# A change to a kernel

A Trainium2 kernel in raw Bass. Each change is traced through the code before it is run; then its result is given, and at the end why.

## The inputs

From the reference program:

~~~python
D_MODEL = 1024
BATCH = 1
SEQ = 512
DEPTH = 2
N_MIXERS = 2
N_NSA_LAYERS = (DEPTH + 1) // 2
N_RG_LAYERS = DEPTH // 2
EPS = 1e-6
NSA_HEADS = 16
NSA_GROUPS = 4
NSA_HPG = NSA_HEADS // NSA_GROUPS
HEAD_DIM = 64
CMP_STRIDE = 16
CMP_BLOCK = 2 * CMP_STRIDE
CMP_HIDDEN = 256
SEL_BLOCK = 64
SEL_TOP_N = 8
WINDOW = 512
Q_BLOCK = 128
N_BRANCH = 3
Q_DIM = NSA_HEADS * HEAD_DIM
KV_DIM = NSA_GROUPS * HEAD_DIM
NSA_IN = Q_DIM + 6 * KV_DIM + N_BRANCH * NSA_HEADS
RNN_WIDTH = 1408
RNN_BLOCKS = 16
RNN_BLOCK_W = RNN_WIDTH // RNN_BLOCKS
CONV_WIDTH = 4
RG_C = 8.0
FFN_HIDDEN = ((8 * D_MODEL // 3 + 255) // 256) * 256
N_ATTN_LAYERS = (DEPTH + 1) // 2
N_RWKV_LAYERS = DEPTH // 2
DA_HEADS = 8
DA_HEAD_DIM = D_MODEL // (2 * DA_HEADS)
DA_QBLOCK = 128
RMS_EPS = 1e-5
RW_HEAD = 64
RW_HEADS = D_MODEL // RW_HEAD
RW_DECAY_LORA = max(32, int(round(1.8 * D_MODEL ** 0.5 / 32)) * 32)
RW_AAA_LORA = max(32, int(round(1.8 * D_MODEL ** 0.5 / 32)) * 32)
RW_GN_EPS = 64e-5
def setup_inputs(seed=0):
    out = dict(first_inputs(seed))
    for name, value in second_inputs(seed + 1).items():
        if name != "x":
            out[name + "_2"] = value
    return out
def setup_inputs(seed=0):
    import zlib
    import numpy as np
    out = dict(_drawn_inputs(seed))
    spreads = {}
    factors = {'nsa_cmp_pos': 3.14,
     'nsa_q_gain': 5.862,
     'nsa_k_gain': 5.378,
     'rg_b_a': 8.0,
     'rg_b_x': 8.0,
     'attn_subln_g_2': 6.655,
     'rw_w1_2': 8.0,
     'rw_w2_2': 8.0,
     'rw_a0_2': 5.053,
     'rw_k_k_2': 7.627,
     'rw_k_a_2': 5.778,
     'rw_lnx_g_2': 21.73,
     'rw_lnx_b_2': 25.229,
     'moe_rg_b_2': 4.776,
     'moe_re_b_2': 6.945}
    for name, (base, spread) in spreads.items():
        noise = np.random.default_rng([zlib.crc32(name.encode()), seed]).standard_normal(out[name].shape)
        drawn = base * np.exp(spread * noise) if base else spread * noise
        out[name] = __import__('jax').numpy.asarray(drawn.astype(out[name].dtype))
    for name, factor in factors.items():
        out[name] = (out[name] * factor).astype(out[name].dtype)
    return out
~~~

## The kernel

This version passes the check below. Parts that the changes do not touch are left out, as marked.

~~~python
import math
from contextlib import ExitStack
import concourse.bass as bass
from concourse import mybir
F32 = mybir.dt.float32
F32R = mybir.dt.float32r
BF16 = mybir.dt.bfloat16
I32 = mybir.dt.int32
U32 = mybir.dt.uint32
P = 128
SEQ = 512
D = 1024
KD = D // P
TC = SEQ // P
HD = 64
# ... lines 16 to 28 left out
        self.eng, self.sem, self.n, self.base = eng, sem, 0, None
    def link(self, ins):
        self.n += 1
        ins.then_inc(self.sem, 1)
        self.eng.wait_ge(self.sem, self.n if self.base is None else self.base + self.n)
        return ins
    def round(self, it, links):
        self.start, self.links = self.n, links
        self.base = it * links
# ... lines 38 to 41 left out
        self.base = None
# ... lines 43 to 63 left out
    def __init__(self, B, name, st, kt, cols, loads, tile=None):
# ... lines 65 to 68 left out
        for dst, src in self.loads:
            sp.dma_start(dst, src).then_inc(self.loaded, 16)
def dense(B, name, n, tiles, kt, kp, width, loads, x, act_body=None, dve_body=None, unrolled=False, xhi=None, xlo=None, is_split=False, pool_body=None, dve_head=None, norm=None, early=None, sp_tail=None, slots=None):
    nc, ACT, ALU = B.nc, B.ACT, B.ALU
    with ExitStack() as st:
# ... lines 74 to 82 left out
        ps = st.enter_context(nc.psum_tensor(name + "_ps", [P, 2 * tiles, SEQ], F32))
# ... lines 84 to 88 left out
        halves = (slice(0, kt // 2), slice(kt // 2, kt))
# ... lines 90 to 168 left out
        def _(dve):
# ... lines 170 to 172 left out
            def body(i, slot, r):
                if is_first(i):
                    src = early.w if early else slots[0]
# ... lines 176 to 207 left out
    def __init__(self, B, name, st, gain, layer, part, scaled, rstd, summed_early=False):
        nc = B.nc
        self.summed_early = summed_early
        self.B, self.gain, self.layer, self.part, self.t, self.rstd = B, gain, layer, part, scaled, rstd
        self.coef = st.enter_context(nc.sbuf_tensor(name + "_coef", [P, KD], F32))
        self.ps = st.enter_context(nc.psum_tensor(name + "_ps", [P, SEQ], F32))
# ... lines 214 to 216 left out
        B = self.B
# ... lines 218 to 220 left out
        B = self.B
# ... lines 222 to 226 left out
        B = self.B
# ... lines 228 to 230 left out
        B = self.B
# ... lines 232 to 234 left out
        B, ALU = self.B, self.B.ALU
        B.nc.vector.scalar_tensor_tensor(out=self.coef[:], in0=B.modT[:, self.layer, self.part + 1], scalar=1.0,
                                         in1=B.cols(self.gain, self.layer * KD, KD), op0=ALU.add, op1=ALU.mult).then_inc(self.coef_ready, 1)
# ... lines 238 to 244 left out
        B, ALU = self.B, self.B.ALU
        B.nc.vector.scalar_tensor_tensor(out=self.t[:, k], in0=B.xT[:, k], scalar=self.coef[:, k:k + 1], in1=self.rstd,
                                         op0=ALU.mult, op1=ALU.mult).then_inc(self.scaled, 1)
    def remainder(self, k, xlo, xhi):
        B, ALU = self.B, self.B.ALU
        return B.nc.vector.scalar_tensor_tensor(out=xlo, in0=self.t[:, k], scalar=B.modT[:, self.layer, self.part, k:k + 1],
                                                in1=xhi.bitcast(F32), op0=ALU.add, op1=ALU.subtract)
def constants(B, norm, early):
    nc, A = B.nc, B.A
    ACT, ALU = B.ACT, B.ALU
    with ExitStack() as st:
        ps = st.enter_context(nc.psum_tensor("c_ps", [P, 7, 512], F32))
# ... lines 257 to 264 left out
        x_loaded, v_loaded = B.sem("x_loaded"), B.sem("v_loaded")
        B.cmp_mask = st.enter_context(nc.sbuf_tensor("c_cmp_mask", [P, TC, 32], F32))
        B.router_loaded = nc.alloc_semaphore("router_loaded")
        B.y_dram = nc.dram_tensor("expert_rows", (MAXB * BLK, D), F32, kind="Internal").ap()
        pool_chain, turned, taken, masks_zero = B.sem("c_pool_chain"), B.sem("c_turned"), B.sem("c_taken"), B.sem("c_masks_zero")
        block = st.enter_context(nc.Block())
        B.vec = {}
# ... lines 272 to 328 left out
        def _(pool):
            chain = Chain(pool, pool_chain)
            chain.link(nc.gpsimd.memset(B.ident[:], 0.0))
            chain.link(nc.gpsimd.affine_select(out=B.ident[:], in_=B.ident[:], compare_op=ALU.not_equal, fill=1.0,
                                               base=0, pattern=[[-1, P]], channel_multiplier=1))
# ... lines 334 to 337 left out
            chain.link(nc.gpsimd.affine_select(out=B.causal[:], in_=B.causal[:], compare_op=ALU.is_ge, fill=NEG,
                                               base=0, pattern=[[-1, P]], channel_multiplier=1))
            chain.link(nc.gpsimd.affine_select(out=B.cmp_mask[:], in_=B.cmp_mask[:], compare_op=ALU.is_ge, fill=NEG,
                                               base=-31, pattern=[[P, TC], [-16, 32]], channel_multiplier=1))
# ... lines 342 to 344 left out
            for h in range(2):
                chain.link(nc.gpsimd.affine_select(out=B.half_in[64 * h:64 * h + 64], in_=B.half_in[64 * h:64 * h + 64],
                                        compare_op=ALU.not_equal, fill=1.0 / HD, base=h,
                                        pattern=[[2, 12], [-1, 24]], channel_multiplier=0))
            chain.link(nc.gpsimd.affine_select(out=B.half_out[:], in_=B.half_out[:], compare_op=ALU.not_equal, fill=1.0,
                                               base=0, pattern=[[-2, 12], [-1, 2], [0, 64]], channel_multiplier=1))
# ... lines 351 to 387 left out
def add_mixed(B, layer, part, tiles=2):
# ... lines 389 to 396 left out
    nc, A, ACT, ALU = B.nc, B.A, B.ACT, B.ALU
# ... lines 398 to 434 left out
def nsa(B):
    nc, A, ACT, ALU = B.nc, B.A, B.ACT, B.ALU
    w_in = A["nsa_w_in"][0].rearrange("(k p) n -> p k n", p=P)
    NC = SEQ // 16 - 1
# ... lines 439 to 447 left out
    with ExitStack() as st:
# ... lines 449 to 463 left out
        sel = x_scope.enter_context(nc.sbuf_tensor("cp_sel", [P, 2, 2, HD], F32))
# ... lines 465 to 477 left out
        with ExitStack() as s2:
# ... lines 479 to 487 left out
            dup = s2.enter_context(nc.sbuf_tensor("cp_dup", [P, 4, SEQ], F32))
# ... lines 489 to 635 left out
            def _(dve):
                chain = Chain(dve, chain_sem)
                def build_rows(v):
# ... lines 639 to 647 left out
                    for s in range(16):
                        src = dup[:, :, 2 * s:2 * s + 16 * (NC - 1) + 1:16]
# ... lines 650 to 701 left out
def nsa_attention(B, projT, kz, kcz, vnat, vcz, gates, ohi, olo, early):
    nc, A, ACT, ALU = B.nc, B.A, B.ACT, B.ALU
    X = mybir.AxisListType.X
    UNITS = [(it, i, b) for it in range(8) for i in range(TC) for b in range(2)]
    U = len(UNITS)
# ... lines 707 to 709 left out
    with ExitStack() as st:
        sb = lambda name, shape, dt=F32: st.enter_context(nc.sbuf_tensor("na_" + name, shape, dt))
# ... lines 712 to 742 left out
        def _(pe):
# ... lines 744 to 771 left out
            def value(u):
                it, i, b = UNITS[u]
                for h in range(2):
                    pe.wait_ge(taken[h], u + 1)
                if it and u % 8 == 0:
                    pe.wait_ge(out_taken, it)
                for c in range(i + 1):
                    for h in range(2):
                        last = nc.tensor.matmul(psO[h * HD:(h + 1) * HD, i * P:(i + 1) * P], vnat[:, c, it // 4 + 2 * b, h * HD:(h + 1) * HD],
                                                probT[:, u % 2, h, c * P:(c + 1) * P], start=(u % 8 == 0), stop=(u % 8 == 7 and c == i))
                last.then_inc(valued, 1)
# ... lines 783 to 945 left out
    nc, A, ACT, ALU = B.nc, B.A, B.ACT, B.ALU
# ... lines 947 to 998 left out
            def link(k, ins):
                ins.then_inc(conv_chain, 1)
                dve.wait_ge(conv_chain, i * 4 + (k + 2))
# ... lines 1002 to 1149 left out
        self.B, self.gain, self.bias, self.layer = B, gain, bias, layer
# ... lines 1151 to 1154 left out
        B, nc = self.B, self.B.nc
# ... lines 1156 to 1163 left out
        B, nc, ACT = self.B, self.B.nc, self.B.ACT
# ... lines 1165 to 1168 left out
        B, nc, ACT = self.B, self.B.nc, self.B.ACT
# ... lines 1170 to 1176 left out
        B, nc, ALU = self.B, self.B.nc, self.B.ALU
# ... lines 1178 to 1181 left out
        B, nc, ALU = self.B, self.B.nc, self.B.ALU
# ... lines 1183 to 1188 left out
def diff_attention(B):
    nc, A, ACT, ALU = B.nc, B.A, B.ACT, B.ALU
# ... lines 1191 to 1194 left out
    N = KD * TC
    LAST = TC - 1
    with ExitStack() as st:
# ... lines 1198 to 1201 left out
        with ExitStack() as s2:
# ... lines 1203 to 1235 left out
            def _(pe):
# ... lines 1237 to 1263 left out
                def value(u):
                    n, i = u // TC, u % TC
                    pe.wait_ge(taken, u + 1)
                    if i == 0:
                        pe.wait_ge(v_taken, n + 1)
                        if n:
                            pe.wait_ge(o_taken, n)
                    for c in range(i + 1):
                        last = nc.tensor.matmul(psO[:, i], diffT[:, u % 2, c * P:(c + 1) * P], vnat[:, n % 2, c], start=(c == 0), stop=(c == i))
                    last.then_inc(valued, 1)
# ... lines 1274 to 1424 left out
GROUPS, EPG = 4, 8
# ... lines 1426 to 1430 left out
def norm_moe(B, layer, gain, bias):
    nc, A, ACT, ALU = B.nc, B.A, B.ACT, B.ALU
    N = f"moe{layer}_"
# ... lines 1434 to 1437 left out
    with ExitStack() as st:
        sb = lambda s, name, shape, dt=F32: s.enter_context(nc.sbuf_tensor(N + name, shape, dt))
# ... lines 1440 to 1443 left out
        with ExitStack() as s2:
# ... lines 1445 to 1452 left out
            before = sb(s2, "before", [P, P])
            g4 = sb(s2, "g4", [P, 3, TC, GROUPS])
            g1 = sb(s2, "g1", [P, 10, TC])
            sel = sb(s2, "sel", [P, TC, GROUPS, EPG])
# ... lines 1457 to 1478 left out
            ps = s2.enter_context(nc.psum_tensor(N + "ps", [P, 8, 512], F32))
# ... lines 1480 to 1492 left out
            gu_done, silu_done, h_ready, h_turned, h_taken, down_done, y_taken = (B.sem(N + s) for s in (
# ... lines 1494 to 1521 left out
            def _(pool):
# ... lines 1523 to 1526 left out
                chain.link(nc.gpsimd.affine_select(out=before[:], in_=before[:], compare_op=ALU.is_ge, fill=1.0, base=0,
                                                   pattern=[[-1, P]], channel_multiplier=1))
# ... lines 1529 to 1546 left out
            def _(pe):
# ... lines 1548 to 1589 left out
                def expert_block(b, s):
                    pe.wait_ge(b_taken, (b + 1) * 2)
                    for k in range(KD):
                        cols = wgu[:, s, k].rearrange("p (g q n) -> p q g n", g=2, q=2)
# ... lines 1594 to 1797 left out
        sb = lambda name, shape: st.enter_context(nc.sbuf_tensor(N + "e_" + name, shape, F32))
# ... lines 1799 to 1801 left out
        ps = st.enter_context(nc.psum_tensor(N + "e_ps", [P, 8, 512], F32))
# ... lines 1803 to 1807 left out
        one = lambda T, c: T[:, c:c + 1]
# ... lines 1809 to 1881 left out
CH = 64
NCH = SEQ // CH
DECAY = math.exp(-0.5)
def rwkv_operands(B, AR, K, Bt, Vn, bonus, scale, l_dram, xt_dram, x_dram):
    nc, A, ACT, ALU = B.nc, B.A, B.ACT, B.ALU
    At, R, S = AR[:, 0], AR[:, 1], AR[:, 1]
    KEY, REC, VAL = 0, 1, 2
    MU = {"a": 4, "w": 3, KEY: 1, REC: 0, VAL: 2}
    WHICH = {KEY: 1, REC: 0, VAL: 2}
# ... lines 1891 to 1893 left out
    with ExitStack() as st:
        sb = lambda s, name, shape, dt=F32: s.enter_context(nc.sbuf_tensor("ro_" + name, shape, dt))
# ... lines 1896 to 1916 left out
        ps = st.enter_context(nc.psum_tensor("ro_ps", [P, 8, SEQ], F32))
# ... lines 1918 to 1922 left out
        shifted, mixed, ring_read, activated, out_done, out_taken = (B.sem("ro_" + x) for x in (
# ... lines 1924 to 1934 left out
        PQ = KD // 2
# ... lines 1936 to 1941 left out
        def _(sp):
# ... lines 1943 to 1946 left out
            for s in range(STEPS):
                if s >= 2:
                    sp.wait_ge(w_split, s - 1)
                src = A["rw_w_rkv_2"][0, WHICH[s // KD]].rearrange("(k p) n -> p k n", p=P)
                sp.dma_start(w[:, s % 2], src[:, :, (s % KD) * P:(s % KD + 1) * P]).then_inc(w_loaded[s % 2], 16)
                if s == 2 * KD + 5:
                    sp.wait_ge(bonus_ready, 1)
                    for h in range(2):
                        for c in range(2):
                            sp.dma_start(bonus[h * HD:(h + 1) * HD, :, c], kn[c * CH:(c + 1) * CH, :, h]).then_inc(bonus_moved, 16)
                    sp.wait_ge(l_act, 4)
                    sp.wait_ge(l_dve, 4)
                    sp.dma_start(l_dram[0].rearrange("p c m t -> p (c m t)"), Lst).then_inc(l_stored[0], 16)
# ... lines 1960 to 1966 left out
            sp.dma_start(l_dram[1].rearrange("p c m t -> p (c m t)"), Lst).then_inc(l_stored[1], 16)
# ... lines 1968 to 1974 left out
        def _(pe):
# ... lines 1976 to 1984 left out
            def outs(u):
                for q, (weights, hid) in enumerate(((a2, hid_a), (w2, hid_w))):
# ... lines 1987 to 1989 left out
                    nc.tensor.matmul(psO[:, q], weights[:, u * P:(u + 1) * P], hid[:], start=True, stop=True).then_inc(out_done, 1)
# ... lines 1991 to 2076 left out
        def _(act):
# ... lines 2078 to 2091 left out
            def take_outs(u):
                for q, (out, bias) in enumerate(((Bt, "rw_a0_2"), (S, "rw_w0_2"))):
                    act.wait_ge(out_done, 2 * u + q + 1)
                    nc.scalar.activation(out[:, u], psO[:, q], ACT.Sigmoid, bias=B.cols(bias, u, 1)).then_inc(out_taken, 1)
# ... lines 2096 to 2105 left out
            def take_values(u):
                act.wait_ge(v_turned, u + 1)
                nc.scalar.activation(Vn[:, u], psV[:, u % 2], ACT.Copy).then_inc(v_taken, 1)
# ... lines 2109 to 2160 left out
        def _(pool):
            for k in range(KD):
                pool.wait_ge(norm.normed, k + 1)
                nc.gpsimd.tensor_scalar(xx[:, k, 0:1], B.xT[:, k, 0:1], -1.0, None, ALU.mult)
                nc.gpsimd.tensor_tensor(xx[:, k, 1:], B.xT[:, k, 0:SEQ - 1], B.xT[:, k, 1:], ALU.subtract).then_inc(shifted, 1)
            for u in range(KD):
                pool.wait_ge(exped, u + 1)
                nc.gpsimd.tensor_tensor(Bt[:, u], Bt[:, u], e[:, u % 2, 1], ALU.mult).then_inc(b_decayed, 1)
                pool.wait_ge(bonused, u + 1)
                nc.gpsimd.tensor_tensor(K[:, u], K[:, u], e[:, u % 2, 1], ALU.mult).then_inc(decayed, 1)
        @block.vector
        def _(dve):
# ... lines 2173 to 2182 left out
                nc.vector.scalar_tensor_tensor(out=ring[:, n % 3], in0=xx[:, k], scalar=B.cols("rw_mu_2", which * KD + k, 1), in1=B.xT[:, k],
                                               op0=ALU.mult, op1=ALU.add).then_inc(mixed, 1)
            def split_weights(s):
                dve.wait_ge(w_hi_done, s + 1)
                nc.vector.tensor_tensor(wlo[:, s % 2], w[:, s % 2], whi[:, s % 2].bitcast(F32), ALU.subtract).then_inc(w_split, 1)
            def split_tiles(q):
                for k in range(KD + 1):
# ... lines 2190 to 2193 left out
                    if k:
                        n = ORDER.index(q) * KD + k - 1
                        dve.wait_ge(x_hi_done, q * KD + k)
                        nc.vector.tensor_tensor(xlo[:, k - 1], ring[:, n % 3], xhi[:, k - 1].bitcast(F32), ALU.subtract).then_inc(x_split, 1)
            def take_key(u):
                dve.wait_ge(step_done, u + 1)
                nc.vector.tensor_scalar(At[:, u], proj[:, u % 2], B.cols("rw_k_k_2", u, 1), None, ALU.mult).then_inc(keyed, 1)
                dve.wait_ge(out_taken, 2 * u + 1)
                link(nc.vector.tensor_scalar(t[:, u % 2], Bt[:, u], B.cols("rw_k_a_2", u, 1), one_less[:, u:u + 1], ALU.mult, ALU.add))
                nc.vector.tensor_tensor(K[:, u], proj[:, u % 2], t[:, u % 2], ALU.mult).then_inc(k_taken, 1)
            def decay(u):
# ... lines 2205 to 2211 left out
                nc.vector.tensor_tensor(d[:, u % 2, 1], run, S[:, u], ALU.subtract).then_inc(differed, 1)
            def take_receptance(u):
# ... lines 2214 to 2220 left out
                nc.vector.tensor_tensor(R[:, u], proj[:, u % 2], e[:, u % 2, 0], ALU.mult).then_inc(r_taken, 1)
# ... lines 2222 to 2236 left out
            for s in range(STEPS):
# ... lines 2238 to 2240 left out
                if q == KEY:
                    take_key(u)
                    if u == KD - 1:
                        dve.wait_ge(out_done, 2 * KD)
# ... lines 2245 to 2280 left out
def rwkv(B):
    nc, A, ACT, ALU = B.nc, B.A, B.ACT, B.ALU
    w_o = A["rw_w_o_2"][0].rearrange("(k p) n -> p k n", p=P)
    with ExitStack() as st:
        sb = lambda s, name, shape, dt=F32: s.enter_context(nc.sbuf_tensor("rw_" + name, shape, dt))
        pb = lambda s, name, shape: s.enter_context(nc.psum_tensor("rw_" + name, shape, F32))
        AR = sb(st, "AR", [P, 2, KD, SEQ])
        K = sb(st, "K", [P, KD, SEQ])
        Bt = sb(st, "B", [P, KD, SEQ])
        Vn = sb(st, "Vn", [P, KD, NCH, HD])
        mixed, R = AR[:, 0], AR[:, 1]
        At = mixed
        bonus = sb(st, "bonus", [P, KD, 2, NCH // 2])
        scale = sb(st, "scale", [P, KD, NCH])
        l_dram = [nc.dram_tensor(f"wkv_l{g}", (P, NCH, KD // 2, CH), F32, kind="Internal").ap() for g in range(2)]
# ... lines 2296 to 2299 left out
        mixed_g = sb(st, "mixed_g", [P, KD, SEQ])
# ... lines 2301 to 2312 left out
def rwkv_result(B, AR, K, Vn, bonus, mixed_g, g_w1, ohi, olo, early):
    nc, A, ACT, ALU = B.nc, B.A, B.ACT, B.ALU
    RP, PQ = 80, KD // 2
# ... lines 2316 to 2318 left out
    with ExitStack() as st:
        sb = lambda name, shape: st.enter_context(nc.sbuf_tensor("rwy_" + name, shape, F32))
# ... lines 2321 to 2323 left out
        ps = st.enter_context(nc.psum_tensor("rwy_ps", [P, 4, SEQ], F32))
        psO = st.enter_context(nc.psum_tensor("rwy_psO", [P, 2, SEQ], F32))
        psH = st.enter_context(nc.psum_tensor("rwy_psH", [RP, 2, SEQ], F32))
        sem = lambda name: B.sem("rwy_" + name)
# ... lines 2328 to 2332 left out
        def _(sp):
            sp.dma_start(w2[:], A["rw_g2_2"][0].rearrange("(k p) n -> p k n", p=RP)).then_inc(w2_loaded, 16)
            g = A["rw_lnx_g_2"][0].rearrange("(u e d) -> e u d", e=2, d=HD)
            for e in range(2):
                sp.dma_start(gain[e * HD:(e + 1) * HD], g[e:e + 1].broadcast_to([HD, KD, HD])).then_inc(gain_loaded, 16)
# ... lines 2338 to 2391 left out
        def _(dve):
# ... lines 2393 to 2397 left out
            for u in range(KD):
                nc.vector.tensor_tensor(y[:, u], y[:, u], over_d(sums[:, 0, u]), ALU.subtract).then_inc(centred, 1)
# ... lines 2400 to 2409 left out
            for u in range(KD + 1):
# ... lines 2411 to 2415 left out
                if u:
                    dve.wait_ge(hi_done, u)
                    nc.vector.tensor_tensor(olo[:, u - 1], gate[:, u - 1], ohi[:, u - 1].bitcast(F32), ALU.subtract)
        @block.gpsimd
        def _(pool):
            for u in range(PQ, KD):
                times_bonus(B, Vn, bonus, u).then_inc(valued, 1)
            pool.wait_ge(gain_loaded, 32)
            for u in range(KD):
                pool.wait_ge(centred, u + 1)
                nc.gpsimd.tensor_tensor(yg[:, u], y[:, u], gain[:, u:u + 1].broadcast_to([P, NCH, HD]), ALU.mult).then_inc(gained, 1)
            pool.wait_ge(valued, KD - PQ)
            for u in range(KD):
                pool.wait_ge(scaled, u + 1)
                nc.gpsimd.tensor_tensor(y[:, u], y[:, u], Vn[:, u], ALU.add).then_inc(added, 1)
def times_bonus(B, Vn, bonus, u):
    v = Vn[:, u].rearrange("p (c q) d -> p c q d", q=2)
    by_chunk = bonus[:, u].rearrange("p q c -> p c q").unsqueeze(3).broadcast_to([P, NCH // 2, 2, HD])
    return B.nc.gpsimd.tensor_tensor(v, v, by_chunk, B.ALU.mult)
def load_blocks(B, sp, l_dram, Ls, loaded):
    H = 32
    for e in range(2):
        for b in range(2):
            at = e * HD + b * H
            src = l_dram[at:at + H, :, :, b * H:(b + 1) * H].rearrange("t c m s -> (c m) t s")
            sp.dma_start(Ls[at:at + H, 0:H * H].rearrange("p (t s) -> p t s", s=H), src).then_inc(loaded, 16)
def inverses(B, dve, Ls, XTs, Xs, tmp, solve_sem, loaded, solved):
    nc, ALU = B.nc, B.ALU
    tt = nc.vector.tensor_tensor
    H = 32
    FLAT = H * H + H
# ... lines 2447 to 2451 left out
    by = lambda T, w: T[:].rearrange("p (b x) -> p b x", x=w * H + w)
    block8 = lambda T: by(T, 8)[:, :, 0:8 * H].rearrange("p b (r q) -> p b r q", q=H)[:, :, :, 0:8]
    square = lambda T: T[:, 0:H * H].rearrange("p (r q) -> p r q", q=H)
    def multiply(out, a, b, after):
        dve.wait_ge(solve_sem, after)
        return step(tt(out, a, b, ALU.mult))
# ... lines 2458 to 2463 left out
    done = step(nc.vector.memset(XTs[:, 0:FLAT:H + 1], 1.0))
    L8, X8 = block8(Ls), block8(XTs)
    for i in range(1, 8):
        t = tmp[:, i % 2, 0:4 * i * i].rearrange("p (b k j) -> p b k j", b=4, k=i)
        done = multiply(t, X8[:, :, 0:i, 0:i], L8[:, :, i:i + 1, 0:i].broadcast_to([P, 4, i, i]), done)
# ... lines 2469 to 2475 left out
    over_i = lambda T, k, i, j: T.unsqueeze(2).broadcast_to([P, k, i, j])
    over_k = lambda T, k, i, j: T.unsqueeze(1).broadcast_to([P, k, i, j])
    got = [0, 0]
    for b in range(2):
        lo, hi = slice(16 * b, 16 * b + 8), slice(16 * b + 8, 16 * b + 16)
        got[b] = multiply(triple(b, 8, 8, 8), over_i(X[:, lo, lo], 8, 8, 8), over_k(L[:, hi, lo], 8, 8, 8), done)
    for b in range(2):
        got[b] = reduce(W[:, b], triple(b, 8, 8, 8), got[b])
    for b in range(2):
        hi = slice(16 * b + 8, 16 * b + 16)
        got[b] = multiply(triple(b, 8, 8, 8), over_i(W[:, b], 8, 8, 8), over_k(X[:, hi, hi].rearrange("p j i -> p i j"), 8, 8, 8), got[b])
# ... lines 2487 to 2493 left out
    for q, (k0, k1, j0, j1) in enumerate(parts):
        shape = (k1 - k0, 16, j1 - j0)
        free[q % 2] = multiply(triple(q % 2, *shape), over_i(X[:, k0:k1, j0:j1], *shape), over_k(L[:, 16:32, j0:j1], *shape), free[q % 2])
# ... lines 2497 to 2500 left out
    dve.wait_ge(solve_sem, done)
    X2 = Xs[:, 256:512].rearrange("p (i j) -> p i j", i=16)
    done = step(nc.vector.tensor_copy(X2.rearrange("p i j -> p j i"), X[:, 16:32, 16:32]))
    free = [done, done]
    parts = [(0, 16, 0, 8, 8), (0, 8, 8, 16, 16), (8, 16, 8, 16, 16)]
    for q, (k0, k1, i0, i1, j1) in enumerate(parts):
        shape = (k1 - k0, i1 - i0, j1)
        free[q % 2] = multiply(triple(q % 2, *shape), over_i(W[:, k0:k1, 0:j1], *shape), over_k(X2[:, i0:i1, 0:j1], *shape), free[q % 2])
        free[q % 2] = done = reduce(X[:, k0:k1, 16 + i0:16 + i1], triple(q % 2, *shape), free[q % 2])
        if q == 1:
            yield
    dve.wait_ge(solve_sem, done)
    nc.vector.tensor_copy(Xs[:].rearrange("p (i k) -> p k i", k=H), X).then_inc(solved, 1)
def wkv(B, AR, K, Bt, Vn, scale, l_dram, xt_dram, x_dram, bonus, mixed_g, tmp, g_w1):
    nc, ACT, ALU = B.nc, B.ACT, B.ALU
    A, R = 0, 1
# ... lines 2517 to 2586 stand in the diff
                g, c, s = n // NCH, n % NCH, n % 2
                if n >= 2:
                    sp.wait_ge(z_done, n - 1)
                for e in range(2):
# ... lines 2591 to 2601 stand in the diff
                    load_blocks(B, sp, l_dram[1], Ls, l_loaded)
                if n == NCH:
                    sp.wait_ge(solved, 1)
                    sp.dma_start(xt_dram[1], XTs[:, 0:H * H]).then_inc(x_stored, 16)
                    sp.dma_start(x_dram[1], Xs[:]).then_inc(x_stored, 16)
                    sp.wait_ge(x_stored, 32)
                    sp.dma_start(g_w1, B.A["rw_g1_2"][0].rearrange("(k p) n -> p k n", p=P)).then_inc(g_w1_loaded, 16)
                load_inverses(n)
            sp.wait_ge(g_w1_loaded, 16)
# ... lines 2611 to 2667 stand in the diff
            products(0)
            turn(0)
            join_first(0)
            join_second(0)
            values_in(0)
            for n in range(N):
# ... lines 2674 to 2698 stand in the diff
                ahead(n + 1, values_in)
        @block.scalar
        def _(act):
# ... lines 2702 to 2709 stand in the diff
                if n == 0:
# ... lines 2711 to 2735 stand in the diff
        def _(dve):
# ... lines 2737 to 2759 stand in the diff
                if n + 1 < N:
                    mask(n + 1)
                if c < NCH - 1:
# ... lines 2763 to 2772 stand in the diff
                if n < NCH - 2:
                    next(second, None)
def more_stages(B):
    return [
        lambda: rg_lru(B),
        lambda: ffn(B, 1),
        lambda: diff_attention(B),
        lambda: norm_moe(B, 0, "ln1_g_2", "ln1_b_2"),
        lambda: rwkv(B),
        lambda: norm_moe(B, 1, "ln1_g_2", "ln1_b_2"),
    ]
def build(nc, A, out):
    B = Build()
    B.nc, B.A, B.out = nc, A, out
    B.ACT, B.ALU = mybir.ActivationFunctionType, mybir.AluOpType
    held = []
    def sem(name):
        held.append(nc.alloc_semaphore(name))
        return held[-1]
    B.sem = sem
# ... lines 2793 to 2796 left out
    B.recycle = recycle
# ... lines 2798 to 2809 left out
    t1 = [flat(s) for s in ("rw_mu_2", "rw_w0_2", "rw_a0_2", "rw_k_k_2", "rw_k_a_2", "rw_lnx_g_2", "rw_lnx_b_2", "rw_r_k_2")]
    t2 = [flat("attn_subln_g_2"), flat("attn_lambda_2", HD), flat("nsa_q_gain", HD), flat("nsa_k_gain", HD)]
    t3 = [flat(s) for s in ("rg_conv_w", "rg_conv_b", "rg_lam", "rg_b_a", "rg_b_x")]
    B.upper_copies = ("nsa_q_gain", "nsa_k_gain")
    B.vector_rows = [t0, t1, t2, t3, [flat("ada_b")]]
    def cols(name, start=0, n=None):
        name = {"q_gain": "nsa_q_gain", "k_gain": "nsa_k_gain"}.get(name, name)
        tile, at, count = B.vec[name]
        n = count if n is None else n
        return B.vecT[:, tile * P + at + start:tile * P + at + start + n]
    B.cols = cols
    B.gate_col = lambda layer, part, k: B.modT[:, layer, part, bass.ds(k, 1)]
    with ExitStack() as st:
        def sb(name, shape, dt=F32):
            return st.enter_context(nc.sbuf_tensor(name, shape, dt))
        B.xT = sb("xT", [P, KD, SEQ])
        B.ident = sb("ident", [P, P])
        B.ones_d = sb("ones_d", [P, P])
        B.ones_p = sb("ones_p", [P, P])
        B.ones = sb("ones", [P, P])
        B.head_mean = sb("head_mean", [P, P])
        B.causal = sb("causal", [P, P])
        B.ident_b = sb("ident_b", [P, P], BF16)
        B.causal_b = sb("causal_b", [P, P], BF16)
        B.cmp_mask_b = sb("cmp_mask_b", [P, TC, 32], BF16)
        B.half_in = sb("half_in", [P, 12, 24])
        B.half_out = sb("half_out", [24, 12, 2, 64])
        B.vecT = sb("vecT", [P, NV * P])
        B.cond = sb("cond", [P, KD])
        B.modT = sb("modT", [P, 2, 6, KD])
        B.wr = sb("wr", [P, 2, KD, GROUPS + EXPERTS])
        B.br = sb("br", [1, 2, GROUPS + EXPERTS])
        B.eps_rms = sb("eps_rms", [P, 1])
        B.eps_ln = sb("eps_ln", [P, 1])
        B.eps_gn = sb("eps_gn", [P, 1])
# ... lines 2845 to 2853 left out
_INS = ["x", "c", "ada_w", "ada_b", "norm1_g", "norm2_g", "nsa_w_in", "nsa_w_out", "nsa_cmp_pos", "nsa_cmp_w1",
        "nsa_cmp_w2", "nsa_q_gain", "nsa_k_gain", "rg_w_in", "rg_conv_w", "rg_conv_b", "rg_w_a", "rg_b_a", "rg_w_x",
        "rg_b_x", "rg_lam", "rg_w_out", "ffn_w_in", "ffn_w_out", "ln1_g_2", "ln1_b_2", "ln2_g_2", "ln2_b_2",
        "attn_w_qkv_2", "attn_w_o_2", "attn_lambda_2", "attn_subln_g_2", "rw_mu_2", "rw_w_rkv_2", "rw_w_o_2",
# ... lines 2858 to 2860 left out
def kernel(**inputs):
# ... lines 2862 to 2866 left out
    arrays, A = {}, {}
    for name in _INS:
        a = _np.ascontiguousarray(inputs[name])
        arrays[f"in_{name}"] = a
        A[name] = nc.dram_tensor(f"in_{name}", a.shape, _mybir.dt.from_np(a.dtype), kind="ExternalInput").ap()
# ... lines 2872 to 2875 left out
~~~

## The check

Each version is built for the chip and then run in the instruction-level simulator with its race detector on. The run must end, and the outputs must be finite and agree with the reference within bounds. A version can fail by a data race, a semaphore race, a deadlock, NaN or inf, wrong values, a read of memory that it has not written, or a refusal by the build. The simulator fills memory that was never written with NaN and refuses most reads of bytes that still belong to an earlier tile.

## Change 1, to the kernel above

~~~diff
--- before.py
+++ after.py
@@ -2517,70 +2517,57 @@
     PQ, N = 4, 2 * NCH
     H = 32
     FLAT = H * H + H
-    GZ, VX, OUT, STATE, PB, PK, TB, TK = range(8)
+    GZ, VX, OUT, STATE, PB, PK, TBK = range(7)
     halves = [slice(0, HD), slice(HD, P)]
     Yn = AR[:, R].rearrange("p u (c t) -> p u c t", t=CH)
     with ExitStack() as st:
         sb = lambda name, shape: st.enter_context(nc.sbuf_tensor("wkv_" + name, shape, F32))
-        diag = [P, 2, PQ, P]
-        Ab, Rb, Bb, Kb = sb("Ab", diag), sb("Rb", diag), sb("Bb", diag), sb("Kb", diag)
-        MakT, MrbT, MrkT = sb("MakT", diag), sb("MrbT", diag), sb("MrkT", diag)
-        Bn, Kn = sb("Bn", diag), sb("Kn", diag)
-        XT, X1, T21 = sb("XT", diag), sb("X1", diag), sb("T21", diag)
-        V1 = sb("V1", [P, PQ, P])
+        pair = [P, 2, PQ, HD]
+        MakT, MrbT, MrkT = sb("MakT", pair), sb("MrbT", pair), sb("MrkT", pair)
+        BKn = sb("BKn", [P, 2, 2, PQ, HD])
+        XT, X1, T21 = sb("XT", pair), sb("X1", pair), sb("T21", pair)
+        V1 = sb("V1", [P, PQ, HD])
         G, Z = sb("G", [P, PQ, HD]), sb("Z", [P, PQ, HD])
         U, Us = sb("U", [P, 2, PQ, HD]), sb("Us", [P, PQ, HD])
         Ls, XTs, Xs = sb("Ls", [P, FLAT]), sb("XTs", [P, FLAT]), sb("Xs", [P, H * H])
-        strict, upto = sb("strict", [P, P]), sb("upto", [P, P])
+        square_masks = sb("square_masks", [P, 2, P])
+        strict, upto = sb("strict", [P, HD]), sb("upto", [P, HD])
         ps = st.enter_context(nc.psum_tensor("wkv_ps", [P, 8, SEQ], F32))
         sem = lambda name: B.sem("wkv_" + name)
         l_loaded, x_stored, g_w1_loaded = sem("l_loaded"), sem("x_stored"), sem("g_w1_loaded")
         solved, x_loaded = sem("solved"), [sem(f"x_loaded{s}") for s in range(2)]
         zero_dve, pool_chain, solve_sem, chain_sem = sem("zero_dve"), sem("pool_chain"), sem("solve"), sem("chain")
-        masks_made, staged = sem("masks_made"), sem("staged")
+        masks_made = sem("masks_made")
         prod_done, turned, masked, bk_taken = sem("prod_done"), sem("turned"), sem("masked"), sem("bk_taken")
         v1_done, v1_taken, xt_done, xt_taken = sem("v1_done"), sem("v1_taken"), sem("xt_done"), sem("xt_taken")
         g_done, g_taken, z_done, z_taken = sem("g_done"), sem("g_taken"), sem("z_done"), sem("z_taken")
         s_done, updated, out_done, y_taken = sem("s_done"), sem("updated"), sem("out_done"), sem("y_taken")
         block = st.enter_context(nc.Block())
-        full_bank = lambda b: ps[:, b].rearrange("p (m t) -> p m t", t=P)
-        into = lambda b, m: full_bank(b)[:, m].rearrange("p (a t) -> p a t", a=2)
-        twice = lambda T: T.unsqueeze(1).broadcast_to([P, 2, HD])
-        first_half = lambda b: full_bank(b)[:, :, 0:HD]
+        heads_of = lambda b: ps[:, b, 0:PQ * HD].rearrange("p (m t) -> p m t", t=HD)
+        both_of = lambda b: ps[:, b].rearrange("p (m a t) -> p m a t", a=2, t=HD)
+        turned_of = ps[:, TBK].rearrange("p (a m t) -> p a m t", a=2, t=HD)
         chunk = lambda c: slice(c * CH, (c + 1) * CH)
-        over4 = lambda m: m.unsqueeze(1).broadcast_to([HD, PQ, HD])
+        over_m = lambda mask: mask[:].unsqueeze(1).broadcast_to([P, PQ, HD])
         updates = lambda n: n - n // NCH
         @block.gpsimd
         def _(pool):
-            for T in (Bb, Ab, Rb):
-                nc.gpsimd.memset(T[:], 0.0)
-            nc.gpsimd.memset(strict[:], 0.0)
             chain = Chain(pool, pool_chain)
-            chain.link(nc.gpsimd.memset(upto[:], 0.0))
+            chain.link(nc.gpsimd.memset(square_masks[:], 0.0))
             sel = nc.gpsimd.affine_select
-            sel(out=strict[:], in_=strict[:], compare_op=ALU.is_ge, fill=1.0, base=0, pattern=[[-1, P]], channel_multiplier=1)
-            chain.link(sel(out=upto[:], in_=upto[:], compare_op=ALU.is_gt, fill=1.0, base=0, pattern=[[-1, P]], channel_multiplier=1))
-            nc.gpsimd.sem_inc(masks_made, 1)
-            for n in range(N):
-                g, c, s = n // NCH, n % NCH, n % 2
-                if n >= 2:
-                    pool.wait_ge(out_done, n - 1)
-                elif n == 0:
-                    pool.wait_ge(zero_dve, 1)
-                for h in halves:
-                    for T, E in ((Bt, Bb), (K, Kb), (AR[:, A], Ab), (AR[:, R], Rb)):
-                        last = nc.gpsimd.tensor_copy(E[h, s, :, h], T[h, PQ * g:PQ * (g + 1), chunk(c)])
-                last.then_inc(staged, 1)
-                if 2 <= n < 2 + KD:
-                    k = n - 2
-                    pool.wait_ge(staged, n + 1)
-                    chain.link(nc.gpsimd.tensor_tensor(mixed_g[:, k, 1:], B.xT[:, k, 0:SEQ - 1], B.xT[:, k, 1:], ALU.subtract))
-                    chain.link(nc.gpsimd.tensor_scalar(mixed_g[:, k, 0:1], B.xT[:, k, 0:1], -1.0, None, ALU.mult))
-                    chain.link(nc.gpsimd.tensor_scalar(mixed_g[:, k], mixed_g[:, k], B.cols("rw_mu_2", 5 * KD + k, 1), None, ALU.mult))
-                    chain.link(nc.gpsimd.tensor_tensor(mixed_g[:, k], mixed_g[:, k], B.xT[:, k], ALU.add))
-                elif n >= 2 + KD and n - 2 - KD < PQ:
-                    pool.wait_ge(staged, n + 1)
-                    chain.link(times_bonus(B, Vn, bonus, n - 2 - KD))
+            for q, compare in ((0, ALU.is_ge), (1, ALU.is_gt)):
+                chain.link(sel(out=square_masks[:, q], in_=square_masks[:, q], compare_op=compare, fill=1.0, base=0, pattern=[[-1, P]], channel_multiplier=1))
+            for q, mask in ((0, strict), (1, upto)):
+                for e, h in enumerate(halves):
+                    nc.gpsimd.tensor_copy(mask[h], square_masks[h, q, h]).then_inc(masks_made, 1)
+                    pool.wait_ge(masks_made, 2 * q + e + 1)
+            for k in range(KD):
+                chain.link(nc.gpsimd.tensor_tensor(mixed_g[:, k, 1:], B.xT[:, k, 0:SEQ - 1], B.xT[:, k, 1:], ALU.subtract))
+                chain.link(nc.gpsimd.tensor_scalar(mixed_g[:, k, 0:1], B.xT[:, k, 0:1], -1.0, None, ALU.mult))
+                chain.link(nc.gpsimd.tensor_scalar(mixed_g[:, k], mixed_g[:, k], B.cols("rw_mu_2", 5 * KD + k, 1), None, ALU.mult))
+                chain.link(nc.gpsimd.tensor_tensor(mixed_g[:, k], mixed_g[:, k], B.xT[:, k], ALU.add))
+            pool.wait_ge(out_done, NCH)
+            for u in range(PQ):
+                chain.link(times_bonus(B, Vn, bonus, u))
         @block.sync
         def _(sp):
             def load_inverses(n):
@@ -2591,11 +2578,11 @@
                     for b in range(2):
                         at = e * HD + b * H
                         src = xt_dram[g][at + c * PQ:at + (c + 1) * PQ].rearrange("m (k i) -> k m i", i=H)
-                        sp.dma_start(XT[at:at + H, s, :, at:at + H], src).then_inc(x_loaded[s], 16)
+                        sp.dma_start(XT[at:at + H, s, :, b * H:(b + 1) * H], src).then_inc(x_loaded[s], 16)
                     at = e * HD
                     src = x_dram[g][at + c * PQ:at + (c + 1) * PQ].rearrange("m (i k) -> i m k", k=H)
-                    sp.dma_start(X1[at:at + H, s, :, at:at + H], src).then_inc(x_loaded[s], 16)
-                    sp.dma_start(T21[at + H:at + HD, s, :, at:at + H], l_dram[g][at + H:at + HD, c, :, 0:H]).then_inc(x_loaded[s], 16)
+                    sp.dma_start(X1[at:at + H, s, :, 0:H], src).then_inc(x_loaded[s], 16)
+                    sp.dma_start(T21[at + H:at + HD, s, :, 0:H], l_dram[g][at + H:at + HD, c, :, 0:H]).then_inc(x_loaded[s], 16)
             sp.wait_ge(zero_dve, 1)
             for n in range(N):
                 if n == 2:
@@ -2611,57 +2598,57 @@
         @block.tensor
         def _(pe):
             mm = nc.tensor.matmul
+            each = [(m, h) for m in range(PQ) for h in halves]
             def products(n):
-                g, c, s = n // NCH, n % NCH, n % 2
-                pe.wait_ge(staged, n + 1)
+                g, c = n // NCH, n % NCH
                 if n:
                     pe.wait_ge(masked, n)
-                for m in range(PQ):
-                    mm(into(PB, m), Bb[:, s, m], twice(AR[:, R, PQ * g + m, chunk(c)]), start=True, stop=True)
-                for m in range(PQ):
-                    last = mm(into(PK, m), Kb[:, s, m], AR[:, :, PQ * g + m, chunk(c)], start=True, stop=True)
+                for m, h in each:
+                    mm(heads_of(PB)[h, m], Bt[h, PQ * g + m, chunk(c)], AR[h, R, PQ * g + m, chunk(c)], start=True, stop=True)
+                for m, h in each:
+                    last = mm(both_of(PK)[h, m], K[h, PQ * g + m, chunk(c)], AR[h, :, PQ * g + m, chunk(c)], start=True, stop=True)
                 last.then_inc(prod_done, 1)
             def turn(n):
-                s = n % 2
+                g, c = n // NCH, n % NCH
                 if n:
                     pe.wait_ge(bk_taken, n)
-                for b, E in ((TB, Bb), (TK, Kb)):
-                    for m in range(PQ):
-                        last = nc.tensor.transpose(full_bank(b)[:, m], E[:, s, m], B.ident[:])
+                for a, T in enumerate((Bt, K)):
+                    for m, h in each:
+                        last = mm(turned_of[h, a, m], T[h, PQ * g + m, chunk(c)], B.ident[h, h], start=True, stop=True)
                 last.then_inc(turned, 1)
             def join_first(n):
                 s = n % 2
                 pe.wait_ge(x_loaded[s], 128 * (n // 2 + 1))
                 if n:
                     pe.wait_ge(xt_taken, n)
-                for m in range(PQ):
-                    last = mm(full_bank(VX)[:, m], T21[:, s, m], XT[:, s, m], start=True, stop=True)
+                for m, h in each:
+                    last = mm(heads_of(VX)[h, m], T21[h, s, m], XT[h, s, m], start=True, stop=True)
                 last.then_inc(v1_done, 1)
             def join_second(n):
                 s = n % 2
                 pe.wait_ge(v1_taken, n + 1)
-                for m in range(PQ):
-                    last = mm(full_bank(VX)[:, m], X1[:, s, m], V1[:, m], start=True, stop=True)
+                for m, h in each:
+                    last = mm(heads_of(VX)[h, m], X1[h, s, m], V1[h, m], start=True, stop=True)
                 last.then_inc(xt_done, 1)
             def values_in(n):
                 g, c, s = n // NCH, n % NCH, n % 2
-                value = lambda m: twice(Vn[:, PQ * g + m, c])
+                value = lambda m, h: Vn[h, PQ * g + m, c]
                 pe.wait_ge(masked, n + 1)
                 if n:
                     pe.wait_ge(z_taken, n)
-                for m in range(PQ):
-                    last = mm(into(GZ, m), MakT[:, s, m], value(m), start=(m == 0), stop=(c == 0 and m == PQ - 1))
+                for m, h in each:
+                    last = mm(heads_of(GZ)[h, m], MakT[h, s, m], value(m, h), start=(m == 0), stop=(c == 0 and m == PQ - 1))
                 if c == 0:
                     last.then_inc(g_done, 1)
                 if n:
                     pe.wait_ge(y_taken, n)
-                for m in range(PQ):
-                    mm(into(OUT, m), MrkT[:, s, m], value(m), start=(m == 0), stop=False)
+                for m, h in each:
+                    mm(heads_of(OUT)[h, m], MrkT[h, s, m], value(m, h), start=(m == 0), stop=False)
                 if c < NCH - 1:
                     pe.wait_ge(bk_taken, n + 1)
                     pe.wait_ge(updated, updates(n))
-                    for m in range(PQ):
-                        mm(into(STATE, m), Kn[:, s, m], value(m), start=(m == 0), stop=False)
+                    for m, h in each:
+                        mm(heads_of(STATE)[h, m], BKn[h, s, 1, m], value(m, h), start=(m == 0), stop=False)
             def ahead(n, part):
                 if n < N:
                     part(n)
@@ -2674,25 +2661,25 @@
                 g, c, s = n // NCH, n % NCH, n % 2
                 if c:
                     pe.wait_ge(updated, updates(n))
-                    for m in range(PQ):
-                        last = mm(into(GZ, m), Ab[:, s, m], twice(U[:, g, m]), start=False, stop=(m == PQ - 1))
+                    for m, h in each:
+                        last = mm(heads_of(GZ)[h, m], AR[h, A, PQ * g + m, chunk(c)], U[h, g, m], start=False, stop=(m == PQ - 1))
                     last.then_inc(g_done, 1)
-                    for m in range(PQ):
-                        mm(into(OUT, m), Rb[:, s, m], twice(U[:, g, m]), start=False, stop=False)
+                    for m, h in each:
+                        mm(heads_of(OUT)[h, m], AR[h, R, PQ * g + m, chunk(c)], U[h, g, m], start=False, stop=False)
                 ahead(n + 1, products)
                 pe.wait_ge(g_taken, n + 1)
                 pe.wait_ge(xt_taken, n + 1)
-                for m in range(PQ):
-                    last = mm(into(GZ, m), XT[:, s, m], twice(G[:, m]), start=True, stop=True)
+                for m, h in each:
+                    last = mm(heads_of(GZ)[h, m], XT[h, s, m], G[h, m], start=True, stop=True)
                 last.then_inc(z_done, 1)
                 ahead(n + 1, turn)
                 pe.wait_ge(z_taken, n + 1)
                 if c < NCH - 1:
-                    for m in range(PQ):
-                        last = mm(into(STATE, m), Bn[:, s, m], twice(Z[:, m]), start=False, stop=(m == PQ - 1))
+                    for m, h in each:
+                        last = mm(heads_of(STATE)[h, m], BKn[h, s, 0, m], Z[h, m], start=False, stop=(m == PQ - 1))
                     last.then_inc(s_done, 1)
-                for m in range(PQ):
-                    last = mm(into(OUT, m), MrbT[:, s, m], twice(Z[:, m]), start=False, stop=(m == PQ - 1))
+                for m, h in each:
+                    last = mm(heads_of(OUT)[h, m], MrbT[h, s, m], Z[h, m], start=False, stop=(m == PQ - 1))
                 last.then_inc(out_done, 1)
                 ahead(n + 1, join_first)
                 ahead(n + 1, join_second)
@@ -2702,8 +2689,7 @@
             copy = lambda out, in_: nc.scalar.activation(out, in_, ACT.Copy)
             def naturals(n):
                 act.wait_ge(turned, n + 1)
-                copy(Bn[:, n % 2], full_bank(TB))
-                copy(Kn[:, n % 2], full_bank(TK)).then_inc(bk_taken, 1)
+                copy(BKn[:, n % 2], turned_of).then_inc(bk_taken, 1)
             def joined(n):
                 s = n % 2
                 act.wait_ge(v1_done, n + 1)
@@ -2711,25 +2697,25 @@
                     act.wait_ge(zero_dve, 1)
                 for e in range(2):
                     at = e * HD
-                    last = copy(V1[at:at + H, :, at + H:at + HD], full_bank(VX)[at:at + H, :, at + H:at + HD])
+                    last = copy(V1[at:at + H, :, H:HD], heads_of(VX)[at:at + H, :, H:HD])
                 last.then_inc(v1_taken, 1)
                 act.wait_ge(xt_done, n + 1)
                 for e in range(2):
                     at = e * HD
-                    last = copy(XT[at:at + H, s, :, at + H:at + HD], full_bank(VX)[at:at + H, :, at + H:at + HD])
+                    last = copy(XT[at:at + H, s, :, H:HD], heads_of(VX)[at:at + H, :, H:HD])
                 last.then_inc(xt_taken, 1)
             naturals(0)
             joined(0)
             for n in range(N):
                 g, c = n // NCH, n % NCH
                 act.wait_ge(g_done, n + 1)
-                copy(G[:], first_half(GZ)).then_inc(g_taken, 1)
+                copy(G[:], heads_of(GZ)).then_inc(g_taken, 1)
                 act.wait_ge(z_done, n + 1)
-                copy(Z[:], first_half(GZ)).then_inc(z_taken, 1)
+                copy(Z[:], heads_of(GZ)).then_inc(z_taken, 1)
                 if n + 1 < N:
                     naturals(n + 1)
                 act.wait_ge(out_done, n + 1)
-                copy(Yn[:, PQ * g:PQ * (g + 1), c], first_half(OUT)).then_inc(y_taken, 1)
+                copy(Yn[:, PQ * g:PQ * (g + 1), c], heads_of(OUT)).then_inc(y_taken, 1)
                 if n + 1 < N:
                     joined(n + 1)
         @block.vector
@@ -2737,23 +2723,17 @@
             tt = nc.vector.tensor_tensor
             for T in (XT, X1, T21):
                 nc.vector.memset(T[:], 0.0)
-            nc.vector.memset(V1[:], 0.0)
-            nc.vector.memset(Kb[:], 0.0).then_inc(zero_dve, 1)
-            for T in (MakT, MrbT):
-                nc.vector.memset(T[:], 0.0)
-            nc.vector.memset(MrkT[:], 0.0).then_inc(zero_dve, 1)
-            dve.wait_ge(zero_dve, 2)
+            nc.vector.memset(V1[:], 0.0).then_inc(zero_dve, 1)
+            dve.wait_ge(zero_dve, 1)
             second = inverses(B, dve, Ls, XTs, Xs, tmp, solve_sem, l_loaded, solved)
             chain = Chain(dve, chain_sem)
             def mask(n):
                 s = n % 2
                 dve.wait_ge(prod_done, n + 1)
-                for h in halves:
-                    tt(MakT[h, s, :, h], full_bank(PK)[h, :, 0:HD], over4(strict[h, h]), ALU.mult)
-                    tt(MrkT[h, s, :, h], full_bank(PK)[h, :, HD:P], over4(upto[h, h]), ALU.mult)
-                    last = tt(MrbT[h, s, :, h], first_half(PB)[h], over4(upto[h, h]), ALU.mult)
-                last.then_inc(masked, 1)
-            dve.wait_ge(masks_made, 1)
+                tt(MakT[:, s], both_of(PK)[:, :, 0], over_m(strict), ALU.mult)
+                tt(MrkT[:, s], both_of(PK)[:, :, 1], over_m(upto), ALU.mult)
+                tt(MrbT[:, s], heads_of(PB), over_m(upto), ALU.mult).then_inc(masked, 1)
+            dve.wait_ge(masks_made, 4)
             mask(0)
             for n in range(N):
                 g, c = n // NCH, n % NCH
@@ -2763,10 +2743,10 @@
                     dve.wait_ge(s_done, updates(n) + 1)
                     over_i = scale[:, PQ * g:PQ * (g + 1), c:c + 1].broadcast_to([P, PQ, HD])
                     if c:
-                        chain.link(tt(Us[:], U[:, g], first_half(STATE), ALU.add))
+                        chain.link(tt(Us[:], U[:, g], heads_of(STATE), ALU.add))
                         tt(U[:, g], Us[:], over_i, ALU.mult).then_inc(updated, 1)
                     else:
-                        tt(U[:, g], first_half(STATE), over_i, ALU.mult).then_inc(updated, 1)
+                        tt(U[:, g], heads_of(STATE), over_i, ALU.mult).then_inc(updated, 1)
                     dve.wait_ge(updated, updates(n) + 1)
                 if n == 0:
                     next(second)
~~~

### Trace

1. The diff, hunk by hunk.
   - Bank names: TB (6) and TK (7) become TBK (6). Ab, Rb, Bb, Kb are dropped. MakT, MrbT, MrkT, XT, X1, T21 shrink from [P,2,4,128] to [P,2,4,64], and V1 to [P,4,64]. Bn and Kn become BKn [P,2,2,4,64]. `square_masks` is new, strict/upto are [P,64], and the semaphore `staged` is gone.
   - Pool: staging copies are gone, masks are cut from squares, mixed_g runs unpaced, and times_bonus runs after `out_done` 8.
   - SP: column offsets of XT, X1 and T21 become head-local.
   - PE: every product becomes two K=64, M=64 matmuls per m, on partitions 0-63 and 64-127. The transposes become matmuls against `B.ident[h, h]`.
   - ACT: one copy into BKn, and the V1, XT, G, Z, Yn copies now read `heads_of`.
   - DVE: fewer memsets, `zero_dve` reaches 1 only, full-partition masks, `masks_made` 4, and `heads_of(STATE)`.

2. Masks. `square_masks` is zeroed and linked. q=0 keeps 0 where p-j>=0 and puts 1 where j>p. q=1 puts 1 where j>=p. `mask[h]` takes `square_masks[h, q, h]`, so row 64+r, column 64+j gives r against j, the same values as the old `strict[h, h]` and `upto[h, h]`. Both selects are linked before any copy. Increments give `masks_made` 1, 2, 3, 4, each followed by its wait 2q+e+1 = 1, 2, 3, 4, and DVE waits for 4. Only Pool increments it, one at a time, so no wait is met by another copy's increment.

3. Is each [64,64] product the old diagonal block? PB: lhsT `Bt[h, PQ*g+m, chunk(c)]` is [64 features, 64 times], rhs R is [64, 64], and the output goes to partitions h. The old `Bb` held zero outside that block, so the nonzero sums are equal. PK: rhs `AR[h, :, u, chunk(c)]` is [64,2,64], output `both_of(PK)[h, m]` is [64,2,64]. With layout (m a t), 4*2*64 = 512 fp32 is exactly one bank. a=0 is A (strict, MakT) and a=1 is R (upto, MrkT), as before.

4. Who orders the direct reads, now that `staged` is gone? Bt, K and AR were likely complete before this block: Pool copied from them at n=0 with only `zero_dve` as a wait. Inside the block the writer to examine is ACT: Yn is `AR[:, R]`, and `copy(Yn[:, PQ*g:PQ*(g+1), c], heads_of(OUT))` overwrites R itself.
   - n=0: `products(0)` reads R chunk 0, and c=0 skips the U product. Yn chunk 0 is written after `out_done` 1, after that read.
   - n=3: `products(3)` ran in trip 2, `heads_of(OUT)` with R chunk 3 runs early in trip 3, and `out_done` 4 comes later on PE. ACT waits for `act.wait_ge(out_done, n + 1)` = 4. `products(4)` reads chunk 4, which is untouched.
   - n=15: g=1, c=7, and Yn is written after `out_done` 16.
   The Trainium skill (TensorE) says matmuls start and complete in program order, even across tiles, so the increment on the last one covers both heads. The overwrite is ordered.

5. Turning. `mm(turned_of[h, a, m], T[h, u, chunk(c)], B.ident[h, h])` gives T.T, [time, feature]. `turned_of` is (a m t), 2*4*64 = 512 fp32, one bank. `B.ident[h, h]` is a true 64x64 identity on either half. `copy(BKn[:, n % 2], turned_of)` has shape [P,2,4,64] on both sides. B is a=0 and K is a=1. Readers use `BKn[h, s, 1, m]` with Vn and `BKn[h, s, 0, m]` with Z, which matches. For the next turn `bk_taken` n is waited. Slot reuse: naturals(n+1) waits for `turned` n+2, issued after the PE reads of trip n-1 in the same slot.

6. Accumulation flags. In GZ, OUT and STATE each head has `start=(m == 0)`. The sequence is (0,h0) start, (0,h1) start, then no start. Does h1's start clear h0's bits? The zero region is bank x quadrants written (PSUM rules in the Trainium skill): h0 holds quadrants 0-1, h1 quadrants 2-3. No clearing crosses. m=1..3 write columns 64-255 with bits clear, so they overwrite, and the later U, Z, AR products accumulate with `start=False`. In Z, `start=True` per m on GZ clears other columns' bits, but those columns are finished and only data is read. At c=0 GZ has only MakT. `updates`: n=0..7 gives 0..7, n=8 gives 7, unchanged.

7. Bank conflicts. Row tile 0 and row tile 64 write the same bank back to back. The quoted AWS guide forbids different row tiles in one bank at once; the measured collision in the same skill text is per bank x quadrant, and quadrants 0-1 against 2-3 run clean for different engines. For two TensorE row tiles only the same-quadrant failure was measured, so some doubt stays. Different engines: PB/PK are reused after `masked`, TBK after `bk_taken`, GZ after `g_taken`/`z_taken`, OUT after `y_taken`, VX after `v1_taken`/`xt_taken`, STATE after `updated`. All these waits remain. Operand starts 0 and 64 are legal tile positions, and lhsT and rhs start on the same partition each time.

8. Inverse tiles. XT old columns at:at+32 with at=64e+32b become b*32. X1 old columns at 64e become 0:32. T21 rows 64e+32.. get 0:32. For partition 96 (e=1, b=1): old column 96 is local 32, equal to b*H. V1 and XT upper-right are columns H:HD on rows at:at+32. The rest must be zero: XT, X1, T21 are memset, then V1 with the increment. SP and ACT wait for `zero_dve` 1, reached by the last memset on the strict-FIFO DVE queue. The data landing of the three memsets before it rests on queue order; the DRAIN warning concerns a consumer without a semaphore, whereas here the increment follows the last write. Eight DMAs per n still give 128 on `x_loaded[s]`.

9. Unwritten reads? MakT, MrkT, MrbT lost their memsets. `MakT[:, s]` has all of [P,4,64] written by one instruction, and so do the others. `masked` is on the third. PE reads slot s only after `masked` n+1. BKn, G, Z are written whole. U[:, g] is written at c=0 before it is read at c=1. The removed second `zero_dve` increment has no waiter left: DVE now waits for 1.

10. WAR on the mask tiles. mask(n+1) writes slot (n+1)%2 after `prod_done` n+2. Those products sit in trip n, after trip n-1's MrbT reads. At n=14 it handles 15, and n=15 calls none.

11. Pool unpaced. mixed_g[:, k] is built from B.xT at once, each step linked: 3 mask links, 32 for mixed_g, 4 for bonus. Could mixed_g share bytes with `tmp` or g_w1? Their definitions in `rwkv` are left out. The earlier version wrote mixed_g[:, 0] at n=2 with `out_done` 1, unordered with the DVE's `next(second)` pieces of n=0 and n=1, so an overlap of tmp with row 0 would already race. The later rows are not settled by printed lines, yet mixed_g has its own `sb` allocation.

12. times_bonus writes Vn[:, 0..3] after `pool.wait_ge(out_done, NCH)` = 8. Group 0's last Vn reader is values_in(7), before `out_done` 8 on PE. values_in(8) reads Vn[:, 4..7]. Disjoint and ordered; the result stage multiplies only u=4..7, so nothing is scaled twice.

13. DVE and ACT operands. `both_of(PK)[:, :, 0]` is [P,4,64] with step 128, one PSUM input plus an SBUF mask broadcast over m. `heads_of(STATE)` is [P,4,64] against U[:, g]. Shapes agree. SBUF use falls, so no sum is needed.

14. Weighing. No certain fault was met. The riskiest new access is R read in place while Yn overwrites it, closed by `act.wait_ge(out_done, n + 1)`. The remaining doubts are row tiles sharing a bank in different quadrants, and the unseen placement of `tmp`. The forecast is a pass.

Verdict before the run: it passes the check (chance of passing: 86 in 100).

### Result

The version passed the check. It also gave the right result on a Trainium2 chip.

## Why change 1 passed

A near version failed with a data race:

~~~text
RaceCondition: Serialization hazard (Pool instruction with Q7 core 0 reading SBUF partitions 64-79 then Pool instruction with Q7 core 4 reading SBUF partitions 64-79): the earlier instruction is Pool instruction #388 and engine Pool is only synchronized with Pool instructions through #384 when the current instruction issues; two Q7 cores both reading, or both writing, the same 16 SBUF partitions at the same time can corrupt data and hang the Pool engine (seen on trn2 hardware). Make the Pool engine wait for the earlier instruction's completion before it issues the current one.
Earlier instruction:
[cut]
~~~

From that version to this one:

~~~diff
--- before.py
+++ after.py
@@ -2558,6 +2558,7 @@
                 chain.link(sel(out=square_masks[:, q], in_=square_masks[:, q], compare_op=compare, fill=1.0, base=0, pattern=[[-1, P]], channel_multiplier=1))
             for q, mask in ((0, strict), (1, upto)):
-                for h in halves:
+                for e, h in enumerate(halves):
                     nc.gpsimd.tensor_copy(mask[h], square_masks[h, q, h]).then_inc(masks_made, 1)
+                    pool.wait_ge(masks_made, 2 * q + e + 1)
             for k in range(KD):
                 chain.link(nc.gpsimd.tensor_tensor(mixed_g[:, k, 1:], B.xT[:, k, 0:SEQ - 1], B.xT[:, k, 1:], ALU.subtract))
~~~

The place most easily broken is Pool, where the masks are cut by halves. `nc.gpsimd.tensor_copy(mask[h], square_masks[h, q, h])` with h starting at 64 has Q7 core 0 working on partitions 64-79. The first mixed_g `tensor_tensor` starts at partition 0, so core 4 works on the same 16 partitions.

`pool.wait_ge(masks_made, 2 * q + e + 1)` keeps them apart. Its last value, 4, holds Pool until the last copy completes, before the `tensor_tensor` issues. The halves among themselves do not clash: partitions 64-79 are always core 0's there. The linked selects protect the first copies.

The near version lacked only this wait. Its message says core 0 then core 4 reading partitions 64-79, Pool instruction #388 earlier, Pool synchronized only through #384. The likely pair is the last `tensor_copy` with start 64 and the first mixed_g operation; the message does not name them. The rule, that two Q7 cores must not read, or write, the same 16 partitions at once, comes from the message.

The kernel before the change also copied by halves, with `pool.wait_ge(staged, n + 1)` before its full-height operations. Elsewhere, R read in place is kept right by `act.wait_ge(out_done, n + 1)`.

The trace in hindsight. The forecast was right. Step 2 met the deciding line and recounted 1, 2, 3, 4 correctly, but used it only to exclude a mixed-up semaphore; the Q7 core overlap with the mixed_g operations was never asked about, so the real risk closed by luck. Step 4 closed the in-place overwrite of R properly. Step 11 rested on left-out definitions for the placement of `tmp`, and step 7 left two row tiles in different quadrants of one bank open. The right result on the chip shows that this arrangement did no visible harm in that run; it does not prove a general rule.

To carry over. When a change puts Pool instructions on operands starting at partition 64 next to Pool instructions starting at 0 that reach the same partitions, count the Q7 cores from each operand's start and check that Pool waits for the earlier one's completion.
